# Two-layer network: chunked recurrent time mixing, feed-forward and attention

A Trainium2 kernel in Tile, and a series of changes to it. Each change is traced through the code, then its result is given.

The part at issue is scan, which walks n from -3 to NK - 1 and in each turn works on up to four head pairs at different stages: A runs the chunk states and output, M finishes the triangular inverse, B builds scores and transposed operands, and C prepares decay and keys. TensorE writes the products of these stages to PSUM tiles that rbank hands out, ScalarE and VectorE evacuate them, GpSimd solves the 16 by 16 diagonal blocks, and DMA moves those blocks through the DRAM tiles s1 and s2. For 0 <= n <= JOINED the method period runs a fixed order with PSUM banks chosen by PLAN. Calls of f pull steps from the generator stream, which splits weights into high and low F32R parts and interleaves projection matmuls with the recurrence. The framework tracks reads and writes of tiles and sets the semaphores; add_manual_dep and behind add scheduling edges on top.

## The inputs

The reference program's inputs, by name, type and shape:

~~~text
x: float32 [1, 256, 2048]
meta_tokens: float32 [16, 2048]
mix_norm_g: float32 [2, 2048]
ffn_norm_g: float32 [2, 2048]
ffn_w_gate: float32 [2, 2048, 5632]
ffn_w_up: float32 [2, 2048, 5632]
ffn_w_down: float32 [2, 5632, 2048]
rwkv_mu: float32 [1, 6, 2048]
rwkv_w_r: float32 [1, 2048, 2048]
rwkv_w_k: float32 [1, 2048, 2048]
rwkv_w_v: float32 [1, 2048, 2048]
rwkv_w_o: float32 [1, 2048, 2048]
rwkv_dec_w0: float32 [1, 2048]
rwkv_dec_w1: float32 [1, 2048, 96]
rwkv_dec_w2: float32 [1, 96, 2048]
rwkv_a_w0: float32 [1, 2048]
rwkv_a_w1: float32 [1, 2048, 96]
rwkv_a_w2: float32 [1, 96, 2048]
rwkv_g_w1: float32 [1, 2048, 256]
rwkv_g_w2: float32 [1, 256, 2048]
rwkv_k_k: float32 [1, 2048]
rwkv_k_a: float32 [1, 2048]
rwkv_r_k: float32 [1, 32, 64]
rwkv_gn_w: float32 [1, 2048]
rwkv_gn_b: float32 [1, 2048]
rwkv_v_w0: float32 [0, 2048]
rwkv_v_w1: float32 [0, 2048, 64]
rwkv_v_w2: float32 [0, 64, 2048]
kv_norm_g: float32 [2048]
sb_w_k: float32 [2048, 2048]
sb_w_v: float32 [2048, 2048]
sb_k_gain: float32 [128]
sb_w_q: float32 [1, 2048, 2048]
sb_q_gain: float32 [1, 128]
sb_w_o: float32 [1, 2048, 2048]
~~~

## The kernel

This version passes the check below. Parts that the changes do not touch are left out, as marked.

~~~python
import math
from contextlib import ExitStack, nullcontext
import numpy as np
import concourse.bacc as bacc
import concourse.bass as bass
import concourse.tile as tile
from concourse import mybir
from concourse.bass_utils import run_bass_kernel_spmd
F32 = mybir.dt.float32
F32R = mybir.dt.float32r
AF = mybir.ActivationFunctionType
ALU = mybir.AluOpType
PSUM = bass.MemoryType.PSUM
D = 2048
NK = D // 128
META = 16
SEQ = 256
T = META + SEQ
F = 5632
NQ = 4
FB = F // 128 // NQ
HD = 64
C = 64
NCH = 4
RMS_EPS = 1e-6
GN_EPS = 64e-5
DEC_C = -math.exp(-0.5)
VEC = ["mu0", "mu1", "mu2", "mu3", "mu4", "mu5", "dec_w0", "a_w0", "k_k", "k_a", "r_k",
       "gn_w", "gn_b", "g_mix0", "g_ffn0", "g_kv", "g_mix1", "g_ffn1"]
NV = len(VEC) * NK + 2
CONST = {}
ALIAS = {"kk": "ld"}
NRAW = 4
NWHL = 6
G0 = 4
NWX = 10
NSQ = 3
RSTEP = 4
NXL = 7
LEAD = 4
DRAIN = {13: 18 / 32, 14: 27 / 32, 15: 1.0}
PSTEP = 8
JOINED = NK - 4
PLAN = {name: bank for bank, names in {
# ... lines 45 to 47 left out
NHEAD = 4
NTAIL = 2
NWARM = 8
KHEAD = 13
KPOOL = 6
ASTRIDE = 2
ASTEP = 4
BUFS = {n: 2 for n in "BK AR0 G An Tt X AK BV0".split()}
BUFS.update(ARV=3, bv=3, pe=4)
def _consts():
# ... lines 58 to 96 left out
    put("reset", np.tile(reset, (128, 1)))
# ... lines 98 to 111 left out
NCONST = CONST_ARR.shape[1]
class Turns:
    def __init__(self, pools):
        self.pools, self.n = pools, 0
    def tile(self, *args, **kw):
        self.n ^= 1
        kw["tag"] = "b"
        return self.pools[1 - self.n].tile(*args, **kw)
class Builder:
# ... lines 121 to 130 left out
    def cst(self, name):
# ... lines 132 to 135 left out
        return t[:, o:o + n]
    def vec(self, name, k):
        if name in VEC:
            i = VEC.index(name) * NK + k
            return self.vecs[:, i:i + 1]
        i = self.dvec[name] + k
        return self.dv[:, i:i + 1]
    def weights(self, src, nk, m):
        return [w for part in self.parts(src, nk, m) for w in part]
    def parts(self, src, nk, m):
        nc = self.nc
        step = max(1, 512 // m)
        for j0 in range(0, nk, 2 * step):
            j1 = min(nk, j0 + 2 * step)
            raw = self.wraw.tile([128, (j1 - j0) * m], F32, name="raw", tag="raw")
            nc.sync.dma_start(raw, src[:, j0 * m:j1 * m])
            for k0 in range(j0, j1, step):
                k1 = min(j1, k0 + step)
                n = (k1 - k0) * m
                self.turn[2] ^= 1
                if self.wx and self.turn[2]:
                    hi, lo = (self.wx.tile([128, n], F32R, name=x, tag="w") for x in ("whi", "wlo"))
                else:
                    hi = self.whl.tile([128, n], F32R, name="whi", tag="whi")
                    lo = self.whl.tile([128, n], F32R, name="wlo", tag="wlo")
                part = raw[:, (k0 - j0) * m:(k1 - j0) * m]
                nc.scalar.copy(hi, part)
                nc.vector.tensor_tensor(lo, part, hi.bitcast(F32), ALU.subtract)
                yield [(hi[:, k * m:(k + 1) * m], lo[:, k * m:(k + 1) * m]) for k in range(k1 - k0)]
    def mmbank(self):
        self.turn[0] ^= 1
        pool, tag = (self.pfr, "fr") if self.wide and self.turn[0] else (self.pmm, "mm")
        return pool.tile([128, 512], F32, name="mm", tag=tag)
    def scbank(self, name):
        self.turn[1] ^= 1
        pool, tag = (self.psd, "sd") if self.turn[1] else (self.psc, "sc")
        return pool.tile([128, 512], F32, name=name, tag=tag)
    def mm3k(self, out, w, x, first, last):
        mm = self.nc.tensor.matmul
        if len(x) == 2:
            mm(out, w[0], x[0], start=first, stop=False)
            mm(out, w[0], x[1], start=False, stop=False)
            return mm(out, w[1], x[0], start=False, stop=last)
        n = x[0].shape[1]
        mm(out[:, :n], w[1], x[0], start=first, stop=False, skip_group_check=True)
        return mm(out, w[0], x[2], start=False, stop=last, skip_group_check=True)
    def scaled(self, dst, out, rs):
# ... lines 183 to 186 left out
        c = self.tp.tile([128, SEQ], F32, name="c", tag="half")
# ... lines 188 to 194 left out
    def whl_pair(self, part):
        nc = self.nc
        n = part.shape[1]
        hi = self.whl.tile([128, n], F32R, name="whi", tag="whi")
        lo = self.whl.tile([128, n], F32R, name="wlo", tag="wlo")
# ... lines 200 to 202 left out
    def proj(self, src, acts, nk=NK, m=128, late=False):
        w = self.weights(src, nk, m)
        out = (self.psd.tile([128, 512], F32, name="mm", tag="sd") if late else self.mmbank())[:m, :acts[0][-1].shape[1]]
# ... lines 206 to 208 left out
    def proj_pair(self, srcs, acts):
# ... lines 210 to 217 left out
        return out
    def proj_steps(self, src, acts, step=None):
        step = step or PSTEP
        w = self.weights(src, NK, 128)
# ... lines 222 to 227 left out
    def pair_tile(self, pool, n):
        t = pool.tile([128, 2 * T], F32R, name="hl", tag="hl")
# ... lines 230 to 243 left out
    def build(self):
        tc, nc = self.tc, self.nc
        with ExitStack() as ctx:
            cp = ctx.enter_context(tc.tile_pool(name="cp", bufs=1))
            self.xs1 = ctx.enter_context(tc.tile_pool(name="xs1", bufs=NK))
            self.whl = ctx.enter_context(tc.tile_pool(name="whl", bufs=NWHL))
            self.consts = cp.tile([128, NC1], F32, name="consts")
            self.vecs = cp.tile([128, NV], F32, name="vecs")
            self.dv = cp.tile([128, 12 * NK + 5], F32, name="dv")
            self.rstd_p = ctx.enter_context(tc.tile_pool(name="rstd", bufs=1))
            self.bank = {}
            for n in ("pmm", "pfr", "psc", "psd"):
                two = [ctx.enter_context(tc.tile_pool(name=f"{n}{i}", bufs=1, space=PSUM))
# ... lines 257 to 262 left out
            self.wraw = ctx.enter_context(tc.tile_pool(name="wraw", bufs=NRAW))
# ... lines 264 to 267 left out
            with ExitStack() as c2:
                self.consts2 = c2.enter_context(tc.tile_pool(name="cp2", bufs=1)).tile(
                    [128, NCONST - NC1], F32, name="consts2")
                nc.scalar.dma_start(self.consts2, self.a["consts"][:, NC1:])
                self.tp = c2.enter_context(tc.tile_pool(name="tp", bufs=3))
                self.hp = c2.enter_context(tc.tile_pool(name="hp", bufs=NK))
                self.xs2 = c2.enter_context(tc.tile_pool(name="xs2b", bufs=NK))
                self.kr = c2.enter_context(tc.tile_pool(name="kr", bufs=NK))
                self.acc = c2.enter_context(tc.tile_pool(name="acc", bufs=2))
# ... lines 277 to 286 left out
    def load_tokens(self):
        nc = self.nc
        nc.scalar.dma_start(self.vecs, self.a["vecs"])
        self.hn = [self.xs2.tile([128, T + 1], F32, name="hn", tag="s") for _ in range(NK)]
        self.x2 = [self.xs1.tile([128, 2 * T], F32, name="xx", tag="hl") for _ in range(NK // 2)]
# ... lines 292 to 328 left out
    def time_mix(self):
        tc, nc, a = self.tc, self.nc, self.a
        hid = self.tc.tile_pool(name="hid", bufs=1)
        self.hid_ctx = ExitStack()
        hid = self.hid_ctx.enter_context(hid)
        self.xs2 = self.hid_ctx.enter_context(tc.tile_pool(name="xs2", bufs=2 * NK))
        self.load_tokens()
        self.vectors()
        self.kp = self.hid_ctx.enter_context(tc.tile_pool(name="kp", bufs=NK))
        self.dram = self.hid_ctx.enter_context(
            tc.tile_pool(name="dr", bufs=2, space=bass.MemoryType.DRAM))
        self.l2 = self.hid_ctx.enter_context(
            tc.tile_pool(name="l2", bufs=2, reuse_waits="tile"))
# ... lines 342 to 344 left out
        with ExitStack() as ctx:
            sp = ctx.enter_context(tc.tile_pool(name="sp", bufs=1, reuse_waits="tile"))
# ... lines 347 to 349 left out
            zero = sp.tile([128, 2, 2, 2, 64], F32, name="zero", tag="X", bufs=BUFS["X"])
            zero = zero.rearrange("p a b c t -> p (a b c t)")[:, :325]
            nc.gpsimd.memset(zero, 0.0)
            for i in range(2):
                st = {}
                for n, w in (("V0", 64),):
                    st[n] = sp.tile([128, w], F32, name=f"{n}_{i}", tag=f"{n}_{i}")
                    nc.gpsimd.memset(st[n], 0.0)
                self.static.append(st)
                z = self.dram.tile([10, 65, 64], F32, name=f"s2_{i}", tag=f"s2_{i}", bufs=1)
# ... lines 360 to 362 left out
            self.blk = [sp.tile([128, 128], F32R, name="blk", tag=f"blk{i}") for i in range(2)]
            for t, n in zip(self.blk, ("blk", "blk64")):
                nc.scalar.copy(t, self.cst(n))
            self.P = sp.tile([128, 17 + 65 * NCH], F32, name="P", tag="P")
# ... lines 367 to 373 left out
    def prologue(self, hid):
        tc, nc, a = self.tc, self.nc, self.a
        V, A = nc.vector, nc.scalar
        with ExitStack() as ctx:
            x0 = ctx.enter_context(tc.tile_pool(name="x0", bufs=NK))
            wx = ctx.enter_context(tc.tile_pool(name="wx", bufs=NWX))
            pt = ctx.enter_context(tc.tile_pool(name="pt", bufs=3))
# ... lines 381 to 383 left out
            od = pt.tile([128, 128], F32, name="od", tag="od", bufs=1)
            V.memset(od, 1.0 / D)
            ss = self.psc.tile([128, 512], F32, name="ss", tag="sc")
            def xtile():
                return pt.tile([128, T], F32, name="xi", tag="xi", bufs=NXL)
            warm = self.psd.tile([128, 512], F32, name="warm", tag="sd")
            for _ in range(NWARM):
                nc.tensor.matmul(warm[:, :128], od, od, start=True, stop=True)
            for k in range(0, NK, 2):
                sq = x0.tile([128, 2 * T], F32, name="sq", tag="hl")
# ... lines 394 to 400 left out
            r = self.rstd_p.tile([128, T], F32, name="rstd", tag="rstd")
            rn = self.rstd_p.tile([128, T], F32, name="rstdt", tag="rstdt")
# ... lines 403 to 407 left out
            def mixed(i, k, out):
                u = pt.tile([128, T], F32, name="u", tag="u", bufs=NSQ)
                A.mul(u, hn[k][:, :T], self.vec(f"mu{i}", k))
                V.scalar_tensor_tensor(out, hn[k][:, 1:], self.vec(f"om{i}", k), u, ALU.mult, ALU.add)
            def mix(i, k, pool):
# ... lines 413 to 416 left out
                hi, lo = (pool.tile([128, T], F32R, name=n, tag="s") for n in ("hi", "lo"))
# ... lines 418 to 420 left out
            ps = [(self.pmm if m < 2 else self.pfr).tile([128, 512], F32, name="mm",
# ... lines 422 to 424 left out
            for m in range(G0):
                raw = self.wraw.tile([128, 1024], F32, name="raw", tag="raw")
                nc.sync.dma_start(raw, a["w_k"][m][:, :1024])
                w0[m, 0], w0[m, 1] = raw[:, :512], raw[:, 512:]
            for j in (2, 3):
                for m in range(G0):
                    w0[m, j] = wx.tile([128, 512], F32, name="raw", tag="w")
# ... lines 432 to 446 left out
            sel = pt.tile([128, 142], F32R, name="selr", tag="sel", bufs=1)
            A.copy(sel, self.cst("sel"))
            kq = [self.psc.tile([128, 512], F32, name="kq", tag="sc") for _ in range(2)]
            self.k = []
            self.rkd = self.dram.tile([32, T], F32, name="rkd", tag="rkd", bufs=1)
            def key_out(m, ps):
                kt = self.kp.tile([128, T], F32, name="kt", tag="kp")
# ... lines 454 to 456 left out
                s2 = xtile() if m < NK - 1 else self.rstd_p.tile([128, T], F32, name="s2",
                                                                 tag="rstdt")
                A.activation(s2, kt, AF.Square, scale=self.vec("k_k", m))
                if m < NK - 1:
                    hs = pt.tile([128, 2 * T], F32R, name="hs", tag="hs", bufs=1)
# ... lines 462 to 471 left out
            late = []
            def head_sq(m, s2):
                o = 14 - 2 * (m % 8)
                out = kq[m // 8][:, :T]
                if m == NK - 1:
                    nc.tensor.matmul(out[:32], self.cst("sel")[:, o:o + 32], s2, start=False,
                                     stop=True, skip_group_check=True)
                    return
                for i in range(2):
                    nc.tensor.matmul(out, sel[:, o:o + 128], s2[:, i * T:i * T + T],
                                     start=m % 8 + i == 0,
                                     stop=i == 1 and m in (NK // 2 - 1, NK - 2))
            def key_max(i):
                t = self.rstd_p.tile([128, T], F32, name="kqs", tag="rstd")[:32]
                V.tensor_scalar(t, kq[i][:32, :T], 1e-24, None, ALU.max)
                return t
            def key_norm(i, t):
                rk = hid.tile([32, T], F32, name="rk", tag="rk")
                t2 = self.rstd_p.tile([128, T], F32, name="kqr", tag="rstdt")[:32]
                A.activation(rk, t, AF.Ln)
                A.activation(rk, rk, AF.Exp, scale=-0.5)
                self.newton(rk, t, 0.0, t2)
                nc.sync.dma_start(self.rkd[16 * i:16 * i + 16], rk[:16])
# ... lines 495 to 500 left out
            def hsplit(t, name):
                m = t.shape[0]
                hi = hid.tile([m, T], F32R, name=name + "h", tag=name + "h")
                lo = hid.tile([m, T], F32R, name=name + "l", tag=name + "l")
# ... lines 505 to 507 left out
            def rest():
# ... lines 509 to 512 left out
                bk = {(i, j): (self.psd if i < 5 else self.pfr).tile(
                    [128, 512], F32, name="lr", tag="sd" if i < 5 else "fr")
                    for i, n in names for j in range(len(n))}
                for k in range(NK):
                    if k % 2 == 0:
                        w = {}
                        da = self.l2.tile([128, 512], F32, name="raw", tag="w2", bufs=2)
                        gg = self.l2.tile([128, 512], F32, name="raw",
# ... lines 521 to 575 left out
    def rstd_of(self, ms):
        nc = self.nc
        r = self.rstd_p.tile([128, T], F32, name="rstd", tag="rstd")
        n = ms.shape[1]
        t = self.rstd_p.tile([128, T], F32, name="rstdt", tag="rstdt")
# ... lines 581 to 584 left out
    def newton(self, r, x, eps, t):
        V = self.nc.vector
# ... lines 587 to 590 left out
    def scan(self, sp):
        self.sp = sp
        self.turn[1] = 0
        self.rot = (self.pfr, "fr"), (self.psc, "sc"), (self.psd, "sd")
        self.steady = False
        ring = sp.tile([128, 4096], F32, name="G", tag="G")
        self.G = ring[:, :5 * 512].rearrange("p (g h q r t) -> p g h q r t", g=5, h=2, q=2, r=2)
# ... lines 598 to 601 left out
        stream = self.stream(pairs)
        left = [0]
        next(stream)
        def fill(k):
            left[0] += k
            while left[0] >= 1:
                left[0] -= 1
                next(stream, 0)
        self.latest = self.outputs = None
        self.load_low(None, pairs[0])
        for n in range(-3, NK):
            get = lambda i: pairs.get(n + i)
            A, M, B, C = get(0), get(1), get(2), get(3)
            if n == -1:
                fill(10)
            f = fill if C else lambda k: fill(k * DRAIN[n])
            self.steady = 0 <= n <= JOINED
            if self.steady:
                self.period(n, A, M, B, C, get(4), f)
                continue
            if n == NK - 1:
                self.rot = self.rot[-1:]
            if M:
                M.inverse()
            if A or C:
                self.split_low(A, C)
            if A:
                A.start()
                A.states()
                A.step(1)
            elif B and not M:
                f(4)
            if B:
                B.chunk0()
                B.chunk0_out()
            if n >= NK - 2:
                fill(1)
            if A:
                A.step(2)
            if n >= NK - 2:
                fill(1)
            if B:
                B.scores(0)
            if A:
                A.step(3)
            if B:
                B.scores(1)
                if A or M:
                    B.solve()
            if n >= NK - 2:
                fill(1)
            if A:
                A.step(4)
            if B:
                B.neg()
            if C:
                C.lora()
            if B:
                B.bonus()
            if B:
                B.tokens()
            if A:
                A.squares = A.parts(A.sq)
            f(6 if n == -1 else 4 if B and not A else 8 + (LEAD if n == -3 else 0))
            if B and n + 2 == NK - 1:
                self.rot = self.rot[1:]
            if M:
                M.left(16)
            if A and M:
                A.deviation()
            elif A:
                A.norm()
            if n == -3:
                pop, head_sq, key_max, key_norm = self.late_keys
                head_sq(*pop())
                late = key_max(1)
            elif n == -1:
                key_norm(1, late)
            f(4)
            if B and not M:
                B.solve()
            if M:
                M.right(16)
            if A and M:
                A.normed(self.filled)
            if A:
                A.gate()
                A.gated()
            f(4)
            if M:
                M.left(32)
            if B:
                B.values()
            f(4)
            if M:
                if B and A:
                    self.turn[1] += 1
                M.right(32)
            self.load_low(M, get(4))
            f(4)
            if M:
                M.apply()
            f(4)
            if M and n >= 0:
                M.trans()
            f(4)
        fill(100)
    def period(self, n, A, M, B, C, D, f):
        M.inverse()
        self.split_low(A, C)
        marks = self.marks = [self.steps[-4]] if self.steps else []
        if n > 0:
            A.right(32)
        else:
            f(3)
        A.start()
        B.scores(0)
        marks.append(B.mark)
        B.scores(1)
        if n > 0:
            A.apply()
            marks.append(A.mark)
        B.chunk0(A.cb)
        B.chunk0_out()
        B.neg()
        B.solve()
        A.trans()
        marks.append(A.mark)
        self.moved = self.last
        self.split_low_rest(A, C)
        A.states()
        A.step(1)
        M.left(16)
        marks.append(M.mark)
        A.step(2)
        B.turned()
        A.step(3)
        M.right(16)
        A.step(4)
        B.tokens(A.copied)
# ... lines 742 to 745 left out
        A.norm()
        f(8)
        M.left(32)
        B.values()
        f(4)
        self.load_low(M, D)
        f(6 if n < JOINED else 4)
        A.gate()
        if n < JOINED:
            A.gated()
            f(6)
            return
        M.right(32)
        self.behind(C.rest, self.filled)
        A.gated(self.filled)
        f(4)
        M.apply()
        f(2)
        M.trans()
        f(2)
    def twice(self, o1, o2):
        x = self.ring.rearrange("p (u x t) -> p u x t", x=4, t=64)
        return x[:, o1 // 256:o2 // 256 + 1:(o2 - o1) // 256].rearrange("p s x t -> p x s t")
    def load_low(self, A, C):
        if not (A or C):
            return
        nc, a = self.nc, self.a
        self.low = self.l2.tile([128, 512], F32, name="w2", tag="w2", bufs=2)
        if C:
            p = C.p
            nc.sync.dma_start(self.low[:, :256], a["lora2"][p][:, :256])
            C.rn = C.t272("rn")
            nc.sync.dma_start(C.rn, self.rkd[2 * p:2 * p + 2].unsqueeze(1).to_broadcast([2, 64, T]))
        if A:
            nc.sync.dma_start(self.low[:, 256:], a["lora2"][A.p][:, 256:512])
    def split_low(self, A, C):
        c = slice(0 if C else 256, 512 if A else 256)
        h = self.l2.tile([128, 512], F32R, name="w2h", tag="w2h", bufs=1)
        l = self.l2.tile([128, 512], F32R, name="w2l", tag="w2l", bufs=1)
        hi = self.nc.scalar.copy(h[:, c], self.low[:, c])
        nosync = mybir.DependencyInfo(mybir.DependencyClass.NoSync, mybir.DependencyReason.DATA)
        self.low_parts = h, l, c, nosync
        if not self.steady:
            self.split_low_rest(A, C)
        if self.latest and not self.steady:
            self.tc.add_manual_dep(hi.ins, self.latest.ins.name, nosync,
                                   reason="weights that land late")
    def split_low_rest(self, A, C):
        h, l, c, nosync = self.low_parts
        lo = self.nc.vector.tensor_tensor(l[:, c], self.low[:, c], h[:, c].bitcast(F32), ALU.subtract)
        if self.steady:
            self.tc.add_manual_dep(lo.ins, self.moved.ins.name, nosync,
                                   reason="behind the transition products")
        for x, o, r in (C, 0, 96), (A, 256, 128):
            if x:
                x.w2 = [(h[:r, i:i + 128], l[:r, i:i + 128]) for i in (o, o + 128)]
    def behind(self, later, earlier):
        if earlier:
            self.tc.add_manual_dep(later.ins, earlier.ins.name, mybir.DependencyInfo(
                mybir.DependencyClass.NoSync, mybir.DependencyReason.DATA), reason="order")
    def rbank(self, name, after=None):
        if self.steady:
            return self.bank[PLAN[name]].tile([128, 512], F32, name=name, tag="b")
        if after is None or self.outputs is None:
            self.turn[1] += 1
        else:
            self.turn[1] = self.outputs + after
        pool, tag = self.rot[self.turn[1] % len(self.rot)]
        return pool.tile([128, 512], F32, name=name, tag=tag)
    def chunks(self, jobs):
# ... lines 816 to 818 left out
        def load():
            if len(raws) < len(todo):
                src, j0, j1 = todo[len(raws)]
                raw = self.wraw.tile([128, (j1 - j0) * 128], F32, name="raw", tag="raw")
# ... lines 823 to 831 left out
        def split(raw, k0, k1):
            hi, lo = self.whl_pair(raw[:, k0 * 128:k1 * 128])
            count[0] += 1
            if 12 < count[0] <= 30:
                self.tc.add_manual_dep(self.cast.ins, self.steps[4 * (count[0] - 4) + 3].ins.name,
                                       nosync, reason="splits in step with their use")
            elif self.steady and count[0] % 8 in (7, 0, 1):
                self.tc.add_manual_dep(self.rest.ins, self.moved.ins.name, nosync,
# ... lines 840 to 855 left out
    def stream(self, pairs):
# ... lines 857 to 877 left out
        for m, k in steps:
            if len(self.wo) <= m:
                pool, tag = ((self.pmm, "mm"), (self.pfr, "fr"), (self.psc, "sc"))[m // 2]
                self.wo.append(pool.tile([128, 512], F32, name="mm", tag=tag)[:, :T])
            while len(self.o) <= k:
                i = len(self.o)
                self.o.append(self.split(self.oraw[i], self.xs1, self.nc.gpsimd if i < KPOOL else None))
                if 0 < i < KPOOL:
                    self.tc.add_manual_dep(self.low_part.ins, self.marks[i - 1].ins.name,
# ... lines 887 to 889 left out
                if KPOOL <= i < KHEAD:
                    self.tc.add_manual_dep(self.low_part.ins, self.moved.ins.name, nosync,
# ... lines 892 to 894 left out
    def finish_h(self, k, n0, first, gains):
        nc = self.nc
        h = self.h[k]
        sq = self.tp.tile([128, T], F32, name="sq", tag="tmp")
        nc.scalar.activation(sq[:, n0:], h[:, n0:], AF.Square)
        if first:
            self.sqacc = self.acc.tile([128, T], F32, name="sqacc", tag="sqacc")
# ... lines 902 to 910 left out
    def wo_first(self):
# ... lines 912 to 915 left out
        for m in range(NK):
            self.h.append(self.hp.tile([128, T], F32, name="h", tag="h"))
            nc.gpsimd.dma_start(self.h[m], a["xT"][:, m, :])
        w4 = self.weights(a["w_o"][nh], NK, 128)
        self.wo.append(self.psd.tile([128, 512], F32, name="mm", tag="sd")[:, :T])
        for k in range(NK - 1):
            self.mm3k(self.wo[nh], w4[k], self.o[k], k == 0, False)
        for m0, m1 in ((0, NHEAD), (NHEAD, nh)):
            raw = self.wraw.tile([128, (m1 - m0) * 128], F32, name="raw", tag="raw")
# ... lines 925 to 942 left out
    def ffn(self, layer, n0):
# ... lines 944 to 949 left out
        for q in range(NQ):
            acts = []
            for j in range(FB):
# ... lines 953 to 956 left out
                t = self.tp.tile([128, T], F32, name="t", tag="tmp")
                self.scaled(t[:, :n], gp, rs)
                s = self.tp.tile([128, T], F32, name="s", tag="tmp2")
# ... lines 960 to 962 left out
                u = self.tp.tile([128, T], F32, name="u", tag="tmp")
# ... lines 964 to 980 left out
    def head_norm(self, x, n, gain, out):
        nc = self.nc
        sq = self.at.tile([128, T], F32, name="hsq", tag="hsq")
        nc.scalar.activation(sq[:, :n], x, AF.Square)
        hs = self.at.tile([128, 2 * T], F32R, name="hs", tag="hs")
        nc.scalar.copy(hs[:, :n], sq[:, :n])
        nc.vector.tensor_tensor(hs[:, T:T + n], sq[:, :n], hs[:, :n].bitcast(F32), ALU.subtract)
        ms = self.pfr.tile([128, 512], F32, name="hms", tag="fr")
        for i in (0, T):
            nc.tensor.matmul(ms[:, :n], self.ones, hs[:, i:i + n], start=i == 0, stop=i > 0)
        y = self.at.tile([128, T], F32, name="hy", tag="hy")
# ... lines 992 to 994 left out
        t = self.at.tile([128, T], F32, name="ht", tag="ht")
# ... lines 996 to 1000 left out
    def attention(self):
        tc, nc, a = self.tc, self.nc, self.a
        rs = self.rs
        with ExitStack() as ctx:
            self.pre = tc.keep_in_program_order(
                nc.scalar.preload_act_table_set("natural_log_exp_and_others"))
            self.at = at = ctx.enter_context(tc.tile_pool(name="at", bufs=2))
            self.ones = at.tile([128, 128], F32R, name="ones", tag="ones", bufs=1)
            nc.scalar.copy(self.ones, self.cst("ones128"))
            self.tri, self.one128, self.ident = (
                at.tile([128, 128], F32R, name=s + "r", tag=s + "r", bufs=1) for s in ("tri", "ones", "ident"))
            for t, s in ((self.tri, "tri"), (self.one128, "ones"), (self.ident, "ident")):
                nc.scalar.copy(t, self.cst(s))
            self.barred = at.tile([128, 416], F32R, name="barred", tag="barred", bufs=1)
# ... lines 1015 to 1017 left out
            def key_norm(m):
                kv = self.kr.tile([128, 2 * T], F32, name="kv", tag="hl")
                k = kv[:, :T]
                Vs.append(kv[:, T:])
                self.head_norm(xs[m], T, self.kgain, k)
                self.dump("K", m, k)
                Ks.append(k)
            first = self.proj_pair((a["sb_w_k"][0], a["sb_w_k"][1]), self.hx2)
            for m in range(NK):
                ps = first[m] if m < 2 else self.proj(a["sb_w_k"][m], self.hx2)
                x = at.tile([128, T], F32, name="kx", tag="kx", bufs=3)
# ... lines 1029 to 1050 left out
    def attn_head(self, m, K, Vv, rs, os):
        nc, a, at = self.nc, self.a, self.at
        PE, V, A = nc.tensor, nc.vector, nc.scalar
        ps = yield from self.proj_steps(a["sb_w_q"][m], self.hx3, ASTEP)
        x = at.tile([128, T], F32, name="qx", tag="kx", bufs=3)
        self.scaled(x[:, :SEQ], ps, rs[:, META:])
        q = at.tile([128, SEQ], F32, name="q", tag="q")
        self.head_norm(x[:, :SEQ], SEQ, self.qgain, q)
        yield 1
        tb = self.pfr.tile([128, 512], F32, name="tbv", tag="fr")
        for i, o in enumerate((0, 128, 144)):
            PE.transpose(tb[:, i * 128:i * 128 + 128], Vv[:, o:o + 128], self.cst("ident"))
        vt = at.tile([128, 384], F32, name="vt", tag="vt")
# ... lines 1064 to 1067 left out
        z = self.psc.tile([128, 512], F32, name="z", tag="sc")
# ... lines 1069 to 1071 left out
        e = at.tile([128, n], F32, name="e", tag="e")
# ... lines 1073 to 1075 left out
        lk = at.tile([128, n], F32, name="lk", tag="lk")
        lkh, lkl = (at.tile([128, n], F32R, name=s, tag=s) for s in ("lkh", "lkl"))
# ... lines 1078 to 1083 left out
        lt = self.psd.tile([128, 512], F32, name="lt", tag="sd")
# ... lines 1085 to 1095 left out
        op = self.psd.tile([128, 512], F32, name="op", tag="sd")
# ... lines 1097 to 1100 left out
        o = at.tile([128, SEQ], F32, name="o", tag="o")
# ... lines 1102 to 1104 left out
HS = (slice(0, 64), slice(64, 128))
ORDER = [(c, (c + i) % 2) for i in (1, 0) for c in range(1, 5)]
class Pair:
# ... lines 1108 to 1110 left out
    def t272(self, name, n=T):
        tag = ALIAS.get(name, name)
        return self.b.sp.tile([128, n], F32, name=name, tag=tag, bufs=BUFS.get(tag, 1))
    def big(self, name, *shape):
        return self.b.sp.tile([128, *shape], F32, name=name, tag=name, bufs=BUFS.get(name, 1))
    def vec(self, name):
        return self.b.vec(name, self.p)
    def head_sums(self, name, block, x, after=None):
# ... lines 1119 to 1122 left out
    def parts(self, x):
        hs = self.b.sp.tile([128, 2 * T], F32R, name="hs", tag="hs")
        self.A.copy(hs[:, :T], x)
        self.rest = self.V.tensor_tensor(hs[:, T:], x, hs[:, :T].bitcast(F32), ALU.subtract)
        return hs
    def lora(self):
# ... lines 1129 to 1136 left out
        L = self.t272("L")
# ... lines 1138 to 1149 left out
        Q = self.t272("Q")
# ... lines 1151 to 1170 left out
        V.scalar_tensor_tensor(AR0[:, 0:2], kk[:, :META].unsqueeze(1).to_broadcast([128, 2, META]),
                               -1.0, P[:, :META].unsqueeze(1).to_broadcast([128, 2, META]),
                               ALU.mult, ALU.mult)
        V.scalar_tensor_tensor(ARV[:, 1], kk[:, META:].rearrange("p (c t) -> p c t", t=C), -1.0,
                               Pc[:, :, :C], ALU.mult, ALU.mult)
        V.scalar_tensor_tensor(kk, ta, 1.0, kk, ALU.add, ALU.mult)
        V.tensor_tensor(self.B0[:, 0:META], kk[:, :META], Q[:, :META], ALU.mult)
        V.tensor_tensor(par(BK, 0, 1), c4(kk), c4(Q), ALU.mult)
        V.tensor_tensor(self.B0[:, 32:32 + META], k2[:, :META], Q[:, :META], ALU.mult)
        V.tensor_tensor(par(BK, 1, 0), c4(k2), c4(Q), ALU.mult)
    def after_v(self, vp):
        A = self.A
        A.copy(self.V0[:, 32:32 + META], vp[:, :META])
        A.copy(self.swapped(), vp[:, META:].rearrange("p (q r t) -> p q r t", q=2, r=2))
    def swapped(self):
        return self.ARV[:, 2].rearrange("p (q r) t -> p q r t", q=2)[:, :, ::-1]
    def after_r(self, rp):
        V = self.V
        V.tensor_tensor(self.AR0[:, 2], rp[:, :META], self.P[:, 1:17], ALU.mult)
        V.tensor_tensor(self.ARV[:, 0], rp[:, META:].rearrange("p (c t) -> p c t", t=C),
                        self.Pc[:, :, 1:], ALU.mult)
        self.rk = self.t272("rs")
        V.scalar_tensor_tensor(self.rk, rp, self.vec("hrk"), self.k2, ALU.mult, ALU.mult)
        self.rk = self.parts(self.rk)
    def chunk0(self, cb=None):
        z0 = cb[:, T + 192:T + 240] if self.b.steady else self.b.rbank("z0")
        for h in HS:
            self.PE.matmul(z0[h, 0:48], self.B0[h], self.AR0[h].rearrange("p s t -> p (s t)"),
                           start=not self.b.steady, stop=True, skip_group_check=True)
        self.z0 = z0
        if not self.b.steady:
            self.chunk0_tokens((z0, z0))
    def chunk0_tokens(self, z0):
        PE, cst = self.PE, self.b.cst
        for z, h in zip(z0, HS):
            PE.matmul(z[h, 256:320], self.B0[h], cst("eye64")[h], start=True, stop=True)
        for z, h in zip(z0, HS):
            PE.matmul(z[h, 320:384], self.V0[h], cst("cen")[h, h], start=True, stop=True)
    def chunk0_out(self):
        cst, z0 = self.b.cst, self.z0
        self.V.tensor_tensor(self.pad[:, :192].rearrange("p (s x) -> p s x", s=3)[:, :, 0:META],
                             z0[:, 0:48].rearrange("p (s t) -> p s t", s=3),
                             cst("m_c0").rearrange("p (s t) -> p s t", s=3), ALU.mult)
        if not self.b.steady:
            self.BV0 = self.big("BV0", 128)
            self.A.copy(self.BV0, z0[:, 256:384])
    def scores(self, i):
        b, p = self.b, self.p
        if i == 0:
            self.sb = [b.rbank("ba"), b.rbank("bb")]
        for c, h in ORDER[4 * i:4 * i + 4]:
            u = (c - 1) * 128
            for s in range(2):
                self.mark = self.PE.matmul(self.sb[h][HS[s], u:u + 128], self.BK[HS[h], c - 1, s],
                               self.ARV[HS[h], 0:2, c - 1],
                               start=True, stop=True)
        if i == 0:
# ... lines 1228 to 1239 left out
        if not b.steady:
            self.blocks16()
    def blocks16(self):
        b = self.b
        s1 = b.dram.tile([10, 65, 64], F32, name="s1", tag="s1")
        for r in range(2):
            b.dq.dma_start(s1.rearrange("(a r) i t -> r i a t", r=2)[r, 0:64], self.five[HS[r], :, r])
        self.As = b.sp.tile([40, 16, 16], F32, name="As", tag="As")
        b.dq.dma_start(self.As, self.diag(s1))
    @staticmethod
    def diag(t):
        f = t.rearrange("s i t -> (s i t)").rearrange("(n x) -> n x", x=16 * 65)
        return f[:, 0:1024].rearrange("n (i t) -> n i t", t=64)[:, :, 0:16]
    def neg(self):
        b = self.b
        b0 = [b.rbank("b00"), b.rbank("b01")]
        for c, h in ORDER:
            q, r = (c - 1) // 2, (c - 1) % 2
            self.PE.matmul(b0[h][HS[r], q * 64:(q + 1) * 64], self.ARV[HS[h], 1, c - 1],
                           self.BK[HS[h], c - 1, r], start=True, stop=True)
        self.An = An = self.big("An", 4, 64)
        if b.steady:
            self.chunk0_tokens(b0)
        for h in range(2):
            self.A.copy(An[:, h * 2:h * 2 + 2].rearrange("p c t -> p (c t)"), b0[h][:, :128])
        if b.steady:
            self.BV0 = self.big("BV0", 128)
            for h, r in enumerate(HS):
                self.A.copy(self.BV0[r], b0[h][r, 256:384])
    def bonus(self):
        bp = self.head_sums("bonus", self.b.blk[0], self.rk, 0)
        self.bv = self.t272("bv")
        self.V.tensor_tensor(self.bv[:, :META], self.V0[:, 32:32 + META], bp[:, :META], ALU.mult)
        c4 = lambda x: x[:, META:].rearrange("p (q r t) -> p q r t", q=2, r=2)
        self.b.last = self.V.tensor_tensor(c4(self.bv), self.swapped(), c4(bp), ALU.mult)
    def solve(self):
        if self.b.steady:
            self.blocks16()
        b, V, As = self.b, self.nc.gpsimd, self.As
        Tm = b.sp.tile([40, 64], F32, name="Tm", tag="Tm")
        for i in range(1, 15):
            n = 15 - i
            t = Tm[:, :i * n].rearrange("p (i t) -> p i t", t=n)
            V.tensor_tensor(t, As[:, 0:i, i:i + 1].to_broadcast([40, i, n]),
                            As[:, i:i + 1, i + 1:].to_broadcast([40, i, n]), ALU.mult)
            V.tensor_tensor(As[:, 0:i, i + 1:], As[:, 0:i, i + 1:], t, ALU.add)
            if i == 1:
                V.memset(As.rearrange("p i t -> p (i t)")[:, ::17], 1.0)
    def inverse(self):
        b = self.b
        s2 = b.s2[self.p % 2]
        b.dq.dma_start(self.diag(s2), self.As)
        self.Tt = self.big("Tt", 5, 64)
        for r in range(2):
            b.dq.dma_start(self.Tt[HS[r]], s2.rearrange("(a r) i t -> r i a t", r=2)[r, 0:64])
    def turned(self):
        b = self.b
        self.tb = tb = b.rbank("tb", 2)
        for r in range(2):
            for q in range(2):
                u = (r * 2 + q) * 128
                self.PE.transpose(tb[:, u:u + 128], self.BK[:, q * 2 + r].rearrange("p s t -> p (s t)"),
                                  b.cst("ident"))
    def tokens(self, after=None):
        b, PE, A = self.b, self.PE, self.A
        if not b.steady:
            self.turned()
        tb = self.tb
        tv = b.rbank("tv", 1)
        for q in range(2):
            PE.transpose(tv[:, q * 128:q * 128 + 128], self.ARV[:, 1, q * 2:q * 2 + 2].rearrange("p c t -> p (c t)"), b.cst("ident"))
        for q in range(2):
            PE.matmul(tv[:, 256 + q * 128:384 + q * 128], self.ARV[:, 2, q * 2:q * 2 + 2].rearrange("p c t -> p (c t)"), b.cst("cen"),
                      start=True, stop=True)
        for r in range(2):
            with b.tc.issue_after(after.ins) if after else nullcontext():
                A.copy(self.G0[:, :, :, r],
                       tb[:, r * 256:r * 256 + 256].rearrange("p (q h t) -> p h q t", q=2, h=2))
        self.AK = self.big("AK", 2, 2, 2, 64)
        A.copy(self.AK[:, :, 0], tv[:, :256].rearrange("p (q h t) -> p q h t", q=2, h=2))
        self.X = X = self.big("X", 2, 2, 2, 64)
        for r in range(2):
            A.copy(X[HS[1 - r], r], tv[HS[1 - r], 256:].rearrange("p (q h t) -> p q h t", q=2, h=2))
    def values(self):
        b, PE, A, X = self.b, self.PE, self.A, self.X
        kv = b.rbank("kv")
        k0 = b.rbank("k0")
        for h in range(2):
            for c in range(1, 5):
                q, r = (c - 1) // 2, (c - 1) % 2
                PE.matmul(kv[HS[r], (h * 2 + q) * 64:(h * 2 + q + 1) * 64],
                          self.G2[HS[1 - r], h, q, r], X[HS[1 - r], r, q, h],
                          start=True, stop=True)
        for h in HS:
            PE.matmul(k0[h, 0:64], self.SC0[h, 0:64], self.BV0[h, 64:128], start=True, stop=True)
        A.copy(self.AK[:, :, 1], kv[:, 0:256].rearrange("p (h q t) -> p q h t", q=2, h=2))
        self.KV0 = self.big("KV0", 64)
        A.copy(self.KV0, k0[:, 0:64])
    def left(self, s):
        b, V, PE = self.b, self.V, self.PE
        Tt, An = self.Tt, self.An
        flat = "p c t -> p (c t)"
        self.Tn = self.big("Tn", 4, 64)
        with b.tc.issue_after(b.last.ins):
            V.transpose(self.Tn.rearrange(flat), Tt[:, :4].rearrange(flat))
        yb = b.rbank(f"yb{s}")
        for i in range(4):
            for r in HS:
                PE.matmul(yb[r, i * 64:i * 64 + 64], An[r, i], Tt[r, i], start=True, stop=True)
        for h in HS:
            w = (Tt[h, 4], self.KV0[h]) if s == 16 else (self.BV0[h, 0:64], self.WV0[h])
            self.mark = PE.matmul(yb[h, 256:320], *w, start=True, stop=True)
        self.Ys = self.big("Ys", 4, 64)
        V.tensor_tensor(self.Ys, yb[:, :256].rearrange("p (c t) -> p c t", t=64),
                        b.cst(f"lv{s}").unsqueeze(1).to_broadcast([128, 4, 64]), ALU.mult)
        if s == 16:
            self.WV0 = self.big("WV0", 64)
            V.tensor_tensor(self.WV0, yb[:, 256:320], self.BV0[:, 64:128], ALU.add)
        else:
            self.S = self.big("S", 5, 64)
            self.A.activation(self.S[:, 1], yb[:, 256:320], AF.Copy, scale=self.pe[:, 0:1])
    def right(self, s):
        zb = self.b.rbank(f"zb{s}")
        for i in range(4):
            for r in HS:
                self.PE.matmul(zb[r, i * 64:i * 64 + 64], self.Tn[r, i], self.Ys[r, i], start=True, stop=True)
        self.b.filled = self.V.tensor_tensor(self.Tt[:, :4], self.Tt[:, :4],
                             zb[:, :256].rearrange("p (c t) -> p c t", t=64), ALU.add)
    def apply(self):
        b, X = self.b, self.X
        wa = b.rbank("wa")
        for h in range(2):
            for c in range(1, 5):
                q, r = (c - 1) // 2, (c - 1) % 2
                self.mark = self.PE.matmul(wa[HS[r], (h * 2 + q) * 128:(h * 2 + q + 1) * 128],
                               self.Tt[HS[r], h * 2 + q], self.AK[HS[r], q, :, h],
                               start=True, stop=True)
        wa4 = wa.rearrange("p (h q s t) -> p q h s t", q=2, h=2, s=2)
        self.Ah = self.big("Ah", 4, 64)
        copy = self.A.copy if b.steady else self.V.tensor_copy
        copy(self.Ah, wa.rearrange("p (a s t) -> p a s t", a=4, s=2)[:, :, 0])
        for r in range(2):
            b.latest = self.A.copy(X[HS[r], r], wa4[HS[r], :, :, 1])
    def trans(self):
        b, V = self.b, self.V
        self.Rh = self.big("Rh", 4, 64)
        self.Mp = self.big("Mp", 4, 64)
        rm = [b.rbank("rm0"), b.rbank("rm1")]
        for c, h in [(1, 0), (2, 1), (3, 0), (4, 1), (1, 1), (2, 0), (3, 1), (4, 0)]:
            q, r = (c - 1) // 2, (c - 1) % 2
            self.mark = self.PE.matmul(rm[r][HS[h], q * 128:q * 128 + 128], self.Ah[HS[r], h * 2 + q],
                           self.G01[HS[r], :, h, q, r], start=True, stop=True)
        for r in range(2):
            x = rm[r][:, :256].rearrange("p (q s t) -> p q s t", q=2, s=2)
            V.tensor_tensor(self.Mp.rearrange("p (q r) t -> p q r t", q=2)[:, :, r], x[:, :, 0],
                            b.cst("eye64").unsqueeze(1).to_broadcast([128, 2, 64]), ALU.add)
            b.last = V.tensor_tensor(self.Rh.rearrange("p (q r) t -> p q r t", q=2)[:, :, r], x[:, :, 1],
                            self.ARV[:, 0].rearrange("p (q r) t -> p q r t", q=2)[:, :, r], ALU.add)
# ... lines 1398 to 1400 left out
    def start(self):
        self.cb = cb = self.b.rbank("cb")
        self.b.outputs = self.b.turn[1]
        for h in HS:
            self.PE.matmul(cb[h, 0:META], self.WV0[h], self.SC0[h, 128:128 + META], start=True, stop=True)
    def states(self):
        PE = self.PE
        for c in range(1, 5):
            q, r = (c - 1) // 2, (c - 1) % 2
            for kind in "sy" if c < 4 else "y":
                for i in range(2):
                    x = self.X[:, r, q, i]
                    w = (self.G0[:, i, q, r], x) if kind == "s" else (x, self.G1[:, i, q, r])
                    PE.matmul(self.half(kind, c, i), *w, start=False, stop=False, skip_group_check=True)
    def step(self, c):
        A, S = self.A, self.S
        for kind in "sy" if c < 4 else "y":
            for i, h in enumerate(HS):
                w = (self.Mp[h, c - 1], S[h, c]) if kind == "s" else (S[h, c], self.Rh[h, c - 1])
                self.PE.matmul(self.half(kind, c, i), *w, start=False, stop=True, skip_group_check=True)
        if c < 4:
            self.copied = A.activation(S[:, c + 1], self.cb[:, T + (c - 1) * 64:T + c * 64],
                                       AF.Copy, scale=self.pe[:, c:c + 1])
            return
        self.y = self.t272("y")
        A.copy(self.y, self.cb[:, :T])
        self.sq = self.t272("sq")
        A.activation(self.sq, self.y, AF.Square)
        self.b.dump("y", self.p, self.y)
    def norm(self):
        self.deviation()
        self.normed()
    def deviation(self):
        A = self.A
        vb = self.head_sums("vb", self.b.blk[1], self.squares)
        self.vb, self.rs2 = vb, rs2 = vb, self.t272("rs2")
        A.activation(rs2, vb, AF.Ln, bias=self.b.gneps)
        A.activation(rs2, rs2, AF.Exp, scale=-0.5)
    def normed(self, after=None):
        V, y, sq, vb, rs2 = self.V, self.y, self.sq, self.vb, self.rs2
        self.b.behind(V.tensor_tensor(sq, rs2, rs2, ALU.mult), after)
        V.scalar_tensor_tensor(sq, vb, GN_EPS, sq, ALU.add, ALU.mult)
        V.scalar_tensor_tensor(rs2, sq, -3.0, rs2, ALU.add, ALU.mult)
        V.tensor_tensor(y, y, rs2, ALU.mult)
        V.scalar_tensor_tensor(y, y, self.vec("mgn"), self.bv, ALU.mult, ALU.add)
    def gate(self):
        b = self.b
        w = self.w2
        self.gp = gp = b.rbank("gp")
        b.mm3k(gp[:, :T], w[0], b.hg[0], True, False)
        b.mm3k(gp[:, :T], w[1], b.hg[1], False, True)
    def gated(self, after=None):
        b = self.b
        o = b.kp.tile([128, T], F32, name="o", tag="kp")
        b.behind(self.V.scalar_tensor_tensor(o, self.y, self.vec("gn_b"), self.gp[:, :T], ALU.add, ALU.mult),
                 after)
        b.dump("o", self.p, o)
        b.oraw.append(o)
# ... lines 1459 to 1495 left out
def kernel(**inputs):
    arrays = prepare(inputs)
    nc = bacc.Bacc("TRN2", target_bir_lowering=False, num_devices=1, dynamic_dma_scratch_size=2048)
    a = {n: nc.dram_tensor(n, v.shape, F32, kind="ExternalInput").ap() for n, v in arrays.items()}
    out = nc.dram_tensor("outT", (D, SEQ), F32, kind="ExternalOutput")
# ... lines 1501 to 1506 left out
~~~

## The check

Each version is built for the chip and then run in the instruction-level simulator with its race detector on. The run must end, and the outputs must be finite and agree with the reference within bounds. A version can fail by a data race (a PSUM bank conflict among them), a semaphore race, a deadlock, NaN or inf, wrong values, a read of memory that it has not written, or a refusal by the build. The simulator fills memory that was never written with NaN and refuses most reads of bytes that still belong to an earlier tile. Tile gives a tile its slot at its first write; tiles of one tag take their slots in the order in which the code first writes them, while other ready work may be reordered; a deadlock over slots is found when the kernel is built.

## Change 1, to the kernel above

~~~diff
--- before.py
+++ after.py
@@ -622,7 +622,7 @@
             if n == NK - 1:
                 self.rot = self.rot[-1:]
             if M:
-                M.inverse()
+                M.inverse(n != -1)
             if A or C:
                 self.split_low(A, C)
             if A:
@@ -645,7 +645,7 @@
             if A:
                 A.step(3)
             if B:
-                B.scores(1)
+                B.scores(1, M.fetch if n == -1 else None)
                 if A or M:
                     B.solve()
             if n >= NK - 2:
@@ -657,12 +657,11 @@
             if C:
                 C.lora()
             if B:
+                B.tokens()
                 B.bonus()
-            if B:
-                B.tokens()
             if A:
                 A.squares = A.parts(A.sq)
-            f(6 if n == -1 else 4 if B and not A else 8 + (LEAD if n == -3 else 0))
+            f({-3: 8 + LEAD, -2: 4, -1: 10, NK - 2: 10}.get(n, 8))
             if B and n + 2 == NK - 1:
                 self.rot = self.rot[1:]
             if M:
@@ -674,9 +673,9 @@
             if n == -3:
                 pop, head_sq, key_max, key_norm = self.late_keys
                 head_sq(*pop())
-                late = key_max(1)
+                keys = key_max(1)
             elif n == -1:
-                key_norm(1, late)
+                key_norm(1, keys)
             f(4)
             if B and not M:
                 B.solve()
@@ -690,9 +689,12 @@
             f(4)
             if M:
                 M.left(32)
-            if B:
+            late = B and A
+            if B and not late:
                 B.values()
             f(4)
+            if late:
+                B.values()
             if M:
                 if B and A:
                     self.turn[1] += 1
@@ -701,10 +703,10 @@
             f(4)
             if M:
                 M.apply()
-            f(4)
+            f(4 if n != -1 else 2)
             if M and n >= 0:
                 M.trans()
-            f(4)
+            f(4 if n not in (-1, NK - 2) else 2)
         fill(100)
     def period(self, n, A, M, B, C, D, f):
         M.inverse()
@@ -712,8 +714,6 @@
         marks = self.marks = [self.steps[-4]] if self.steps else []
         if n > 0:
             A.right(32)
-        else:
-            f(3)
         A.start()
         B.scores(0)
         marks.append(B.mark)
@@ -725,25 +725,38 @@
         B.chunk0_out()
         B.neg()
         B.solve()
+        if n == 0:
+            f(3)
         A.trans()
         marks.append(A.mark)
         self.moved = self.last
         self.split_low_rest(A, C)
         A.states()
         A.step(1)
-        M.left(16)
-        marks.append(M.mark)
-        A.step(2)
-        B.turned()
-        A.step(3)
-        M.right(16)
-        A.step(4)
-        B.tokens(A.copied)
+        if n > 0:
+            M.left(16)
+            marks.append(M.mark)
+            A.step(2)
+            B.turned()
+            A.step(3)
+            M.right(16)
+            A.step(4)
+            B.tokens(A.copied)
+        else:
+            B.turned()
+            A.step(2)
+            M.left(16)
+            A.step(3)
+            B.tokens(A.copied)
+            A.step(4)
+            M.right(16)
         B.bonus()
         A.squares = A.parts(A.sq)
         C.lora()
         f(8 if n > 0 else 5)
-        A.norm()
+        A.deviation()
+        if n < JOINED:
+            A.normed()
         f(8)
         M.left(32)
         B.values()
@@ -1214,7 +1227,7 @@
         if not self.b.steady:
             self.BV0 = self.big("BV0", 128)
             self.A.copy(self.BV0, z0[:, 256:384])
-    def scores(self, i):
+    def scores(self, i, between=None):
         b, p = self.b, self.p
         if i == 0:
             self.sb = [b.rbank("ba"), b.rbank("bb")]
@@ -1238,12 +1251,14 @@
             self.V.tensor_tensor(b.twice(o1 + h * 256, o2 + h * 256),
                                  self.sb[h].rearrange("p (x s t) -> p x s t", x=4, s=2), m2, ALU.mult)
         if not b.steady:
-            self.blocks16()
-    def blocks16(self):
+            self.blocks16(between)
+    def blocks16(self, between=None):
         b = self.b
         s1 = b.dram.tile([10, 65, 64], F32, name="s1", tag="s1")
         for r in range(2):
             b.dq.dma_start(s1.rearrange("(a r) i t -> r i a t", r=2)[r, 0:64], self.five[HS[r], :, r])
+        if between:
+            between()
         self.As = b.sp.tile([40, 16, 16], F32, name="As", tag="As")
         b.dq.dma_start(self.As, self.diag(s1))
     @staticmethod
@@ -1285,13 +1300,17 @@
             V.tensor_tensor(As[:, 0:i, i + 1:], As[:, 0:i, i + 1:], t, ALU.add)
             if i == 1:
                 V.memset(As.rearrange("p i t -> p (i t)")[:, ::17], 1.0)
-    def inverse(self):
+    def inverse(self, fetched=True):
         b = self.b
-        s2 = b.s2[self.p % 2]
-        b.dq.dma_start(self.diag(s2), self.As)
+        self.s2 = b.s2[self.p % 2]
+        b.dq.dma_start(self.diag(self.s2), self.As)
+        if fetched:
+            self.fetch()
+    def fetch(self):
+        b = self.b
         self.Tt = self.big("Tt", 5, 64)
         for r in range(2):
-            b.dq.dma_start(self.Tt[HS[r]], s2.rearrange("(a r) i t -> r i a t", r=2)[r, 0:64])
+            b.dq.dma_start(self.Tt[HS[r]], self.s2.rearrange("(a r) i t -> r i a t", r=2)[r, 0:64])
     def turned(self):
         b = self.b
         self.tb = tb = b.rbank("tb", 2)
~~~

This change splits M.inverse at n == -1 so that M.fetch runs inside B.blocks16, puts B.tokens ahead of B.bonus, moves B.values and several f calls, reorders the n == 0 period, and separates deviation from normed. Two things are to be checked: whether Tt is loaded from s2 after As has been stored there, and whether normed has run on A.y before A.gated reads it in every steady period.

At n == -1, `M.inverse(n != -1)` issues only `b.dq.dma_start(self.diag(self.s2), self.As)`. `B.scores(1, M.fetch if n == -1 else None)` then reaches `blocks16`, which calls M.fetch before B's As is written. Both Tt loads read rows 0:64 of the same DRAM tile `self.s2` and are traced after the store, so they wait for its completion. M.left(16), the first reader of Tt, is traced later. This place holds.

JOINED is NK - 4 = 12 and `self.steady = 0 <= n <= JOINED`, so thirteen periods run. `A.deviation()` runs in all of them, but `A.normed()` stands under `if n < JOINED`, which covers n = 0 to 11. At n == 12 the remaining code is f calls, M.left(32), B.values, load_low, A.gate, M.right(32), `self.behind(C.rest, self.filled)`, `A.gated(self.filled)`, apply and trans. None of them calls normed, and the calls in scan at n >= 13 act on later pairs.

Pair 12's y is therefore still `A.copy(self.y, self.cb[:, :T])` from step(4), without rs2, mgn or self.bv. gated forms (y + gn_b) * gp from it and appends that to b.oraw, so finite but wrong rows enter the output projection.

Verdict: it gives wrong values.

Result: the version gave wrong values.

~~~text
output 0 (1, 256, 2048): relative error 2.075e+00 (under 2e-2 is asked for); farthest at (0, 189, 1182): 9442.4267578125 for -552.2963256835938
~~~

## Change 2, to the kernel above

This one passes the check and is taken as given; a later change starts from it.

~~~diff
--- before.py
+++ after.py
@@ -622,7 +622,7 @@
             if n == NK - 1:
                 self.rot = self.rot[-1:]
             if M:
-                M.inverse()
+                M.inverse(n != -1)
             if A or C:
                 self.split_low(A, C)
             if A:
@@ -645,7 +645,7 @@
             if A:
                 A.step(3)
             if B:
-                B.scores(1)
+                B.scores(1, M.fetch if n == -1 else None)
                 if A or M:
                     B.solve()
             if n >= NK - 2:
@@ -657,12 +657,11 @@
             if C:
                 C.lora()
             if B:
+                B.tokens()
                 B.bonus()
-            if B:
-                B.tokens()
             if A:
                 A.squares = A.parts(A.sq)
-            f(6 if n == -1 else 4 if B and not A else 8 + (LEAD if n == -3 else 0))
+            f({-3: 8 + LEAD, -2: 4, -1: 10, NK - 2: 10}.get(n, 8))
             if B and n + 2 == NK - 1:
                 self.rot = self.rot[1:]
             if M:
@@ -674,9 +673,9 @@
             if n == -3:
                 pop, head_sq, key_max, key_norm = self.late_keys
                 head_sq(*pop())
-                late = key_max(1)
+                keys = key_max(1)
             elif n == -1:
-                key_norm(1, late)
+                key_norm(1, keys)
             f(4)
             if B and not M:
                 B.solve()
@@ -690,9 +689,12 @@
             f(4)
             if M:
                 M.left(32)
-            if B:
+            late = B and A
+            if B and not late:
                 B.values()
             f(4)
+            if late:
+                B.values()
             if M:
                 if B and A:
                     self.turn[1] += 1
@@ -701,10 +703,10 @@
             f(4)
             if M:
                 M.apply()
-            f(4)
+            f(4 if n != -1 else 2)
             if M and n >= 0:
                 M.trans()
-            f(4)
+            f(4 if n not in (-1, NK - 2) else 2)
         fill(100)
     def period(self, n, A, M, B, C, D, f):
         M.inverse()
@@ -712,8 +714,6 @@
         marks = self.marks = [self.steps[-4]] if self.steps else []
         if n > 0:
             A.right(32)
-        else:
-            f(3)
         A.start()
         B.scores(0)
         marks.append(B.mark)
@@ -725,40 +725,58 @@
         B.chunk0_out()
         B.neg()
         B.solve()
+        if n == 0:
+            f(3)
         A.trans()
         marks.append(A.mark)
         self.moved = self.last
         self.split_low_rest(A, C)
         A.states()
         A.step(1)
-        M.left(16)
-        marks.append(M.mark)
-        A.step(2)
-        B.turned()
-        A.step(3)
-        M.right(16)
-        A.step(4)
-        B.tokens(A.copied)
+        if n > 0:
+            M.left(16)
+            marks.append(M.mark)
+            A.step(2)
+            B.turned()
+            A.step(3)
+            M.right(16)
+            A.step(4)
+            B.tokens(A.copied)
+        else:
+            B.turned()
+            A.step(2)
+            M.left(16)
+            A.step(3)
+            B.tokens(A.copied)
+            A.step(4)
+            M.right(16)
         B.bonus()
         A.squares = A.parts(A.sq)
         C.lora()
         f(8 if n > 0 else 5)
-        A.norm()
+        A.deviation()
+        if n < JOINED:
+            A.normed()
         f(8)
         M.left(32)
         B.values()
         f(4)
         self.load_low(M, D)
-        f(6 if n < JOINED else 4)
-        A.gate()
         if n < JOINED:
+            f(6)
+            A.gate()
             A.gated()
             f(6)
             return
+        f(4)
         M.right(32)
-        self.behind(C.rest, self.filled)
-        A.gated(self.filled)
+        A.normed(self.filled)
+        for x in C.received:
+            self.behind(x, self.filled)
         f(4)
+        A.gate()
+        A.gated()
+        f(2)
         M.apply()
         f(2)
         M.trans()
@@ -1187,11 +1205,12 @@
     def after_r(self, rp):
         V = self.V
         V.tensor_tensor(self.AR0[:, 2], rp[:, :META], self.P[:, 1:17], ALU.mult)
-        V.tensor_tensor(self.ARV[:, 0], rp[:, META:].rearrange("p (c t) -> p c t", t=C),
-                        self.Pc[:, :, 1:], ALU.mult)
+        r = V.tensor_tensor(self.ARV[:, 0], rp[:, META:].rearrange("p (c t) -> p c t", t=C),
+                            self.Pc[:, :, 1:], ALU.mult)
         self.rk = self.t272("rs")
-        V.scalar_tensor_tensor(self.rk, rp, self.vec("hrk"), self.k2, ALU.mult, ALU.mult)
+        rk = V.scalar_tensor_tensor(self.rk, rp, self.vec("hrk"), self.k2, ALU.mult, ALU.mult)
         self.rk = self.parts(self.rk)
+        self.received = r, rk, self.rest
     def chunk0(self, cb=None):
         z0 = cb[:, T + 192:T + 240] if self.b.steady else self.b.rbank("z0")
         for h in HS:
@@ -1214,7 +1233,7 @@
         if not self.b.steady:
             self.BV0 = self.big("BV0", 128)
             self.A.copy(self.BV0, z0[:, 256:384])
-    def scores(self, i):
+    def scores(self, i, between=None):
         b, p = self.b, self.p
         if i == 0:
             self.sb = [b.rbank("ba"), b.rbank("bb")]
@@ -1238,12 +1257,14 @@
             self.V.tensor_tensor(b.twice(o1 + h * 256, o2 + h * 256),
                                  self.sb[h].rearrange("p (x s t) -> p x s t", x=4, s=2), m2, ALU.mult)
         if not b.steady:
-            self.blocks16()
-    def blocks16(self):
+            self.blocks16(between)
+    def blocks16(self, between=None):
         b = self.b
         s1 = b.dram.tile([10, 65, 64], F32, name="s1", tag="s1")
         for r in range(2):
             b.dq.dma_start(s1.rearrange("(a r) i t -> r i a t", r=2)[r, 0:64], self.five[HS[r], :, r])
+        if between:
+            between()
         self.As = b.sp.tile([40, 16, 16], F32, name="As", tag="As")
         b.dq.dma_start(self.As, self.diag(s1))
     @staticmethod
@@ -1285,13 +1306,17 @@
             V.tensor_tensor(As[:, 0:i, i + 1:], As[:, 0:i, i + 1:], t, ALU.add)
             if i == 1:
                 V.memset(As.rearrange("p i t -> p (i t)")[:, ::17], 1.0)
-    def inverse(self):
+    def inverse(self, fetched=True):
         b = self.b
-        s2 = b.s2[self.p % 2]
-        b.dq.dma_start(self.diag(s2), self.As)
+        self.s2 = b.s2[self.p % 2]
+        b.dq.dma_start(self.diag(self.s2), self.As)
+        if fetched:
+            self.fetch()
+    def fetch(self):
+        b = self.b
         self.Tt = self.big("Tt", 5, 64)
         for r in range(2):
-            b.dq.dma_start(self.Tt[HS[r]], s2.rearrange("(a r) i t -> r i a t", r=2)[r, 0:64])
+            b.dq.dma_start(self.Tt[HS[r]], self.s2.rearrange("(a r) i t -> r i a t", r=2)[r, 0:64])
     def turned(self):
         b = self.b
         self.tb = tb = b.rbank("tb", 2)
~~~

## Change 3, on top of change 2

This one passes the check and is taken as given; later changes start from it.

~~~diff
--- before.py
+++ after.py
@@ -773,14 +773,12 @@
         A.normed(self.filled)
         for x in C.received:
             self.behind(x, self.filled)
-        f(4)
-        A.gate()
-        A.gated()
-        f(2)
+        f(6)
         M.apply()
         f(2)
         M.trans()
-        f(2)
+        A.gate()
+        A.gated()
     def twice(self, o1, o2):
         x = self.ring.rearrange("p (u x t) -> p u x t", x=4, t=64)
         return x[:, o1 // 256:o2 // 256 + 1:(o2 - o1) // 256].rearrange("p s x t -> p x s t")
~~~

## Change 4, on top of change 3

~~~diff
--- before.py
+++ after.py
@@ -622,7 +622,7 @@
             if n == NK - 1:
                 self.rot = self.rot[-1:]
             if M:
-                M.inverse(n != -1)
+                M.inverse()
             if A or C:
                 self.split_low(A, C)
             if A:
@@ -645,7 +645,7 @@
             if A:
                 A.step(3)
             if B:
-                B.scores(1, M.fetch if n == -1 else None)
+                B.scores(1)
                 if A or M:
                     B.solve()
             if n >= NK - 2:
~~~

This change drops the deferred M.fetch at n == -1, so M.inverse stores As to s2 and loads Tt at once, before B.scores. Two things are to be checked: whether both loads of Tt wait for the store of As into s2, and whether the single slot of As passes from M.inverse to B.blocks16 with nothing that waits in a circle.

`M.inverse()` takes `fetched=True`, so the store `b.dq.dma_start(self.diag(self.s2), self.As)` is followed at once by the two loads into `self.Tt[HS[r]]`. The store covers 40 blocks of 16 by 16, 10,240 words, and the loads read rows 0:64 of all ten matrices of that tile, those blocks included. The Trainium skill's page "DMA: Bandwidth & Descriptors" says that a shared queue does not order two DMAs and that the completion semaphore does. s2 is a tracked tile and the loads are traced after the store, so both get that wait.

At n == -1, M is pair 0 and B is pair 1. As has one slot. Pair 0's As was solved at n == -2 through `if B and not M:`, and its last reader is this store. Pair 1 first writes As in blocks16, traced afterwards, so it waits for the store. The store needs pair 0's solve and no score of pair 1. Tt has two slots, so the loads wait for no earlier Tt, and the s1 stores issued behind them on b.dq follow. `B.scores(1)` leaves `between` as None, so fetch is called once and nothing closes a circle.

Verdict: it passes the check.

Result: the version passed the check.

## Change 5, on top of change 3

~~~diff
--- before.py
+++ after.py
@@ -657,11 +657,12 @@
             if C:
                 C.lora()
             if B:
+                (f if C else fill)(1)
+                B.bonus()
                 B.tokens()
-                B.bonus()
             if A:
                 A.squares = A.parts(A.sq)
-            f({-3: 8 + LEAD, -2: 4, -1: 10, NK - 2: 10}.get(n, 8))
+            f({-3: 8 + LEAD, -2: 3, -1: 9, NK - 3: 6, NK - 2: 10}.get(n, 8))
             if B and n + 2 == NK - 1:
                 self.rot = self.rot[1:]
             if M:
@@ -692,9 +693,10 @@
             late = B and A
             if B and not late:
                 B.values()
-            f(4)
             if late:
+                f(2)
                 B.values()
+            f(2 if late else 4)
             if M:
                 if B and A:
                     self.turn[1] += 1
@@ -733,30 +735,19 @@
         self.split_low_rest(A, C)
         A.states()
         A.step(1)
-        if n > 0:
-            M.left(16)
-            marks.append(M.mark)
-            A.step(2)
-            B.turned()
-            A.step(3)
-            M.right(16)
-            A.step(4)
-            B.tokens(A.copied)
-        else:
-            B.turned()
-            A.step(2)
-            M.left(16)
-            A.step(3)
-            B.tokens(A.copied)
-            A.step(4)
-            M.right(16)
+        M.left(16)
+        marks.append(M.mark)
+        A.step(2)
+        B.turned()
+        A.step(3)
+        M.right(16)
+        A.step(4)
+        B.tokens(A.copied)
         B.bonus()
         A.squares = A.parts(A.sq)
         C.lora()
         f(8 if n > 0 else 5)
-        A.deviation()
-        if n < JOINED:
-            A.normed()
+        A.norm()
         f(8)
         M.left(32)
         B.values()
@@ -777,7 +768,7 @@
         M.apply()
         f(2)
         M.trans()
-        A.gate()
+        A.gate("k0")
         A.gated()
     def twice(self, o1, o2):
         x = self.ring.rearrange("p (u x t) -> p u x t", x=4, t=64)
@@ -803,7 +794,7 @@
         self.low_parts = h, l, c, nosync
         if not self.steady:
             self.split_low_rest(A, C)
-        if self.latest and not self.steady:
+        if self.latest and not (self.steady and A.p):
             self.tc.add_manual_dep(hi.ins, self.latest.ins.name, nosync,
                                    reason="weights that land late")
     def split_low_rest(self, A, C):
@@ -1466,10 +1457,10 @@
         V.scalar_tensor_tensor(rs2, sq, -3.0, rs2, ALU.add, ALU.mult)
         V.tensor_tensor(y, y, rs2, ALU.mult)
         V.scalar_tensor_tensor(y, y, self.vec("mgn"), self.bv, ALU.mult, ALU.add)
-    def gate(self):
+    def gate(self, bank="gp"):
         b = self.b
         w = self.w2
-        self.gp = gp = b.rbank("gp")
+        self.gp = gp = b.rbank(bank)
         b.mm3k(gp[:, :T], w[0], b.hg[0], True, False)
         b.mm3k(gp[:, :T], w[1], b.hg[1], False, True)
     def gated(self, after=None):
~~~

This change puts B.bonus before B.tokens, shifts f counts, gives n == 0 the common period order, calls A.norm() in every period, passes "k0" to the last steady A.gate, and widens the self.latest edge in split_low. Two things are to be checked: whether the k0 bank is free when A.gate("k0") writes it, and whether vb, rs2 and y hold deviation's inputs and results at every normed.

`B.values()` fills k0 with two matmuls and reads it with `A.copy(self.KV0, k0[:, 0:64])`, both traced before `M.right(32)`. The zb32, wa, rm0 and rm1 tiles that follow are read inside right, apply and trans, before `A.gate("k0")`. Whichever of them shared the bank, its reader is earlier, and gate's first product is issued with first=True. The k0 place holds.

deviation leaves r = 1/sqrt(vb + eps) in rs2 and does not change y. normed then overwrites both: sq becomes (vb + GN_EPS) * r * r, about 1, rs2 becomes (1 - 3) * r = -2r, and y becomes y * (-2r) * mgn + bv. For n = 0 to 11 `A.norm()` runs this once.

At n == 12 `A.norm()` runs it too, and the unchanged `A.normed(self.filled)` after `M.right(32)` runs it again. vb is still intact, but rs2 is now -2r: sq becomes 4, rs2 becomes (4 - 3) * (-2r) = -2r, and the finished y is multiplied by -2r * mgn a second time with bv added again. gated reads that y, so pair 12 sends finite but wrong rows through `b.oraw` into the output.

Verdict: it gives wrong values.

Result: the version gave wrong values.

~~~text
output 0 (1, 256, 2048): relative error 2.798e-01 (under 2e-2 is asked for); farthest at (0, 205, 1218): 272.93072509765625 for -1126.94189453125
~~~
